# A change to a kernel

A Trainium2 kernel in raw Bass. Each change is traced through the code before it is run; then its result is given, and at the end why.

## The inputs

From the reference program:

~~~python
D_MODEL = 1024
BATCH = 1
SEQ = 256
DEPTH = 1
CHUNK = 64
N_HEADS_A = 16
HEAD_A = D_MODEL // N_HEADS_A
WIDTH_A = N_HEADS_A * HEAD_A
D_DECAY_LORA = 64
D_AAA_LORA = 64
D_GATE_LORA = 160
GN_EPS = 64e-5
SPLITS_A = (WIDTH_A, WIDTH_A, WIDTH_A, D_DECAY_LORA, D_AAA_LORA, D_GATE_LORA)
COLS_A = sum(SPLITS_A)
GMLP_CHUNK = 2 * CHUNK
N_GROUPS_B = 8
GROUP_B = 128
WIDTH_B = N_GROUPS_B * GROUP_B
LN_EPS = 1e-5
N_BRANCHES = 2
IN_COLS = COLS_A + 2 * WIDTH_B + N_BRANCHES * D_MODEL
N_EXPERTS = 32
TOP_K = 4
D_FF_EXPERT = D_MODEL
SWIGLU_LIMIT = 7.0
SWIGLU_ALPHA = 1.702
MOE_BLOCK = 128
RMS_EPS = 1e-5
kernel_name = "hybrid_rwkv7_gmlp_gated_moe_block"
_drawn_inputs = setup_inputs
def setup_inputs(seed: int = 0) -> dict:
    key = jax.random.key(seed)
    ks = jax.random.split(key, 32)
    L, D = DEPTH, D_MODEL
    f32 = jnp.float32
    def nrm(k, shape, scale):
        return jax.random.normal(k, shape, f32) * scale
    return {
        "x": jax.random.normal(ks[0], (BATCH, SEQ, D), f32),
        "norm1_g": 1.0 + nrm(ks[1], (L, D), 0.05),
        "w_in": nrm(ks[2], (L, D, IN_COLS), D ** -0.5),
        "b_gate": nrm(ks[3], (L, N_BRANCHES * D), 0.1),
        "time_mix": jax.random.uniform(ks[4], (L, COLS_A), f32),
        "w_decay_up": nrm(ks[5], (L, D_DECAY_LORA, WIDTH_A), D_DECAY_LORA ** -0.5),
        "w0": jax.random.uniform(ks[6], (L, WIDTH_A), f32, minval=-5.0, maxval=-1.0),
        "a_up": nrm(ks[7], (L, D_AAA_LORA, WIDTH_A), D_AAA_LORA ** -0.5),
        "a0": nrm(ks[8], (L, WIDTH_A), 0.1),
        "g_up": nrm(ks[9], (L, D_GATE_LORA, WIDTH_A), D_GATE_LORA ** -0.5),
        "k_k": 0.85 + nrm(ks[10], (L, WIDTH_A), 0.05),
        "k_a": 1.0 + nrm(ks[11], (L, WIDTH_A), 0.05),
        "r_k": nrm(ks[12], (L, WIDTH_A), 0.1),
        "gn_w": 1.0 + nrm(ks[13], (L, WIDTH_A), 0.05),
        "gn_b": nrm(ks[14], (L, WIDTH_A), 0.02),
        "ln_v_g": 1.0 + nrm(ks[15], (L, WIDTH_B), 0.05),
        "ln_v_b": nrm(ks[16], (L, WIDTH_B), 0.02),
        "w_spatial": nrm(ks[17], (L, N_GROUPS_B, GMLP_CHUNK, GMLP_CHUNK), GMLP_CHUNK ** -0.5),
        "b_spatial": 1.0 + nrm(ks[18], (L, N_GROUPS_B, GMLP_CHUNK), 0.1),
        "w_out": nrm(ks[19], (L, D, D), D ** -0.5),
        "norm2_g": 1.0 + nrm(ks[20], (L, D), 0.05),
        "w_router": nrm(ks[21], (L, D, N_EXPERTS), D ** -0.5),
        "b_router": nrm(ks[22], (L, N_EXPERTS), 0.01),
        "w_gate_up": nrm(ks[23], (L, N_EXPERTS, D, 2 * D_FF_EXPERT), D ** -0.5),
        "b_gate_up": nrm(ks[24], (L, N_EXPERTS, 2 * D_FF_EXPERT), 0.02),
        "w_down": nrm(ks[25], (L, N_EXPERTS, D_FF_EXPERT, D), D_FF_EXPERT ** -0.5),
        "b_down": nrm(ks[26], (L, N_EXPERTS, D), 0.02),
        "norm_f_g": 1.0 + nrm(ks[27], (D,), 0.05),
    }
def setup_inputs(seed=0):
    import zlib
    import numpy as np
    out = dict(_drawn_inputs(seed))
    spreads = {}
    factors = {'a0': 2.706, 'gn_b': 3.046, 'ln_v_b': 4.28, 'b_gate_up': 5.598, 'b_down': 6.461}
    for name, (base, spread) in spreads.items():
        noise = np.random.default_rng([zlib.crc32(name.encode()), seed]).standard_normal(out[name].shape)
        drawn = base * np.exp(spread * noise) if base else spread * noise
        out[name] = __import__('jax').numpy.asarray(drawn.astype(out[name].dtype))
    for name, factor in factors.items():
        out[name] = (out[name] * factor).astype(out[name].dtype)
    return out
~~~

## The kernel

This version passes the check below. Parts that the changes do not touch are left out, as marked.

~~~python
import numpy as np
import concourse.bass as bass
from concourse import mybir
from contextlib import ExitStack
T, D = 256, 1024
P = 128
KT = D // P
TB = T // P
HEADS, HD = 16, 64
CH = 64
NCH = T // CH
PAIRS = HEADS * NCH
# ... lines 13 to 24 left out
for _name, _n in (("mix_r", KT), ("mix_k", KT), ("mix_v", KT), ("mix_lora", 3),
                  ("w0", KT), ("a0", KT), ("k_k", KT), ("k_a", KT), ("r_k", KT),
# ... lines 27 to 32 left out
for _name, _n in (("vectors", HEAD), ("ident", P), ("before", P), ("ones", P), ("iota_slot", 2 * SLOTS), ("iota_exp", EXPERTS),
                  ("gmask", P), ("headones", P), ("causal", P), ("carry", T), ("half_ident", CH), ("centre", CH)):
# ... lines 35 to 48 left out
def swapped(a, axis=-1):
    a = np.moveaxis(np.asarray(a), axis, -1)
    a = a.reshape(*a.shape[:-1], KT, 2, HD)[..., ::-1, :].reshape(a.shape)
# ... lines 52 to 57 left out
    for (kind, i), (at, c0, n) in W_IN.items():
        flat[at:at + D * n].reshape(P, KT, n)[...] = w[:, c0:c0 + n].reshape(KT, P, n).transpose(1, 0, 2)
    return flat
def feature_columns(b_gate, time_mix, w0, a0, k_k, k_a, r_k, gn_w, gn_b, norm2_g):
    mix = time_mix[0]
    of = dict(mix_r=mix[0:D], mix_k=mix[D:2 * D], mix_v=swapped(mix[2 * D:3 * D]), mix_lora=np.concatenate([mix[3 * D:3 * D + 2 * P], np.tile(mix[3 * D + 2 * P:], 4)]),
              w0=w0[0], a0=a0[0], k_k=k_k[0], k_a=k_a[0], r_k=r_k[0], b_ga=swapped(b_gate[0, 0:D]), b_gb=swapped(b_gate[0, D:2 * D]),
# ... lines 65 to 70 left out
def constants(vectors):
# ... lines 72 to 75 left out
        at, n = CST[name]
# ... lines 77 to 81 left out
    put("headones", p // HD == j // HD)
    put("before", p < j)
    put("ones", 1.0)
# ... lines 85 to 88 left out
    put("half_ident", p % HD == np.arange(HD)[None, :])
    put("centre", (p % HD == np.arange(HD)[None, :]) - 1.0 / HD)
    return c
def build(nc, cst, x, xt, w_in, w_decay_up, a_up, g_up, ln_v_g, ln_v_b, w_spatial, b_spatial, w_out, w_router, b_router,
# ... lines 93 to 95 left out
    V, S, G, E = nc.vector, nc.scalar, nc.gpsimd, nc.tensor
    MUL, ADD, SUB = ALU.mult, ALU.add, ALU.subtract
    ctx = ExitStack()
    with ctx:
# ... lines 100 to 102 left out
        def at(name, off, cols, dt=fp32, parts=P):
            assert BASE + off + 4 * cols <= TOP, (name, off, cols)
            return nc.alloc_sbuf_tensor_at(name, [parts, cols], dt, offset=BASE + off)
        class Map:
            def __init__(self, lo, hi):
                self.at, self.hi = lo, hi
            def take(self, name, cols, dt=fp32, parts=P):
                t = at(name, self.at, cols, dt, parts)
                self.at += -(-4 * cols // 32) * 32
# ... lines 112 to 128 left out
        VC = at("VC", VREG, NCH * KT * HD)
# ... lines 130 to 136 left out
        sw = m1.take("sw", KT * T)
        sa = m1.take("sa", KT * T)
        zk = m1.take("zk", KT * T)
        upw = m1.take("upw", D)
        zl = [m1.take(f"zl{i}", T) for i in range(3)]
# ... lines 142 to 147 left out
        nk = m1.take("nk", KT * T)
        bf = [m1.take(f"bf{b}", 2 * T) for b in range(2)]
        sqb = [m1.take(f"sqb{b}", T) for b in range(2)]
# ... lines 151 to 168 left out
        zs = [at(f"zs{b}", FRONT + 45 * KB + 2 * KB * b, KT * HD) for b in range(2)]
        rb = at("rb", FRONT + 49 * KB, KT * HD)
        ub = at("ub", FRONT + 51 * KB, KT * HD)
        ysq = at("ysq", FRONT + 53 * KB, KT * HD)
        rd = at("rd", FRONT + 55 * KB, KT * HD)
        yn = [at(f"yn{q}", FRONT + 57 * KB + 2 * KB * q, KT * HD) for q in range(3)]
# ... lines 175 to 177 left out
        t1 = at("t1", FRONT + 67 * KB, KT * HD)
# ... lines 179 to 213 left out
        def C(name, rows=slice(0, P)):
            a, n = CST[name]
            return cs_[rows, a:a + n]
        def vcol(name, i=0):
            return vec[:, VEC[name][0] + i:VEC[name][0] + i + 1]
        scr_a = nc.dram_tensor("scr_a", [P, 32, 32], fp32).ap()
        scr_x = nc.dram_tensor("scr_x", [P, 32, 32], fp32).ap()
        ps = ctx.enter_context(nc.psum_tensor("ps", [P, 8 * 512], fp32))
        def bank(b, lo=0, n=512, parts=slice(0, P)):
            return ps[parts, 512 * b + lo:512 * b + lo + n]
        def sem(name):
            return ctx.enter_context(nc.semaphore(name))
        wa_full = [sem(f"wa_full{i}") for i in range(8)]
        names = ("act_ready aff_in at_done at_out b0_ready b_in bk_out bonus_done bv_ready cst_in csum_ready dec_ready "
# ... lines 228 to 230 left out
                 "mT_ready mT_rest m_ready mask_ready mixed neg_max nf_in npass_ready nrm_done nrm_log nrm_out "
                 "o_out og_ready oh_ready oht_done oht_out ones_set out_done pieces_read plast_out pos_done pos_moved proj_done "
                 "pv_done q_ready r_done r_out rd_ready rest_summed rk_done rn_ready s_done s_out sc_done sig_done sk_done "
                 "sp_done sp_out sq_ready ss_ready stored sumsq tk_done tr_done turned_in u_done u_out "
                 "lead_in lead_next_in n1_act n1_dve n1_pe turned_next_in turned_rest_in z_scaled "
                 "ug_ready up_done up_sig upw_in v_out var_done vc_out vn_ready w1_done w1_out wo_read wr_ready ws_in wst_ready "
                 "x1_ready x21_done x21_out x2_ps x_in x_st xrms xt_half xt_in xt_out y_done y_out yk_done "
                 "yn_ready ys_done ysl_out ysq_out z_copied ").split()
        sm = {n: sem(n) for n in names}
# ... lines 240 to 261 left out
        FILL = [["b6 s2 s3", "s4 s5 b7", "s6 s7"], ["a0 a1", "a2", "a3"], ["a4 a5", "a6", "a7"], ["", "", ""]]
# ... lines 263 to 281 left out
        def hrows(hh):
            return slice(HD * hh, HD * hh + HD)
# ... lines 284 to 343 left out
        def _(sp):
# ... lines 345 to 347 left out
            for i, (k0, k1) in enumerate(LEAD):
                sp.dma_start(xT0[:, (KT if i else 0) + k0 * T:KT + k1 * T], xt[:, (KT if i else 0) + k0 * T:KT + k1 * T]).then_inc(sm[("turned_in", "turned_next_in", "turned_rest_in")[i]], 16)
                for n in range(2):
                    cols = slice(k0 * P, k1 * P)
                    sp.dma_start(unit(n)[:, cols], w_in_block("a", n)[:, cols]).then_inc((sm["lead_in"], sm["lead_next_in"], unit_sem("a", n))[i], 16)
            sp.dma_start(cs_[:, 0:HEAD + P], cst[:, 0:HEAD + P]).then_inc(sm["head_in"], 16)
            for n, (c0, w) in enumerate(A_COLS):
# ... lines 355 to 358 left out
                if n == 4:
                    sp.dma_start(upw[0:LORA, :], w_decay_up[0]).then_inc(sm["upw_in"], 16)
                    sp.dma_start(upw[LORA:P, :], a_up[0]).then_inc(sm["upw_in"], 16)
# ... lines 362 to 444 left out
            pool.wait_ge(sm["feat_ready"], KT)
            pool.dma_start(wsr[:, :], w_spatial).then_inc(sm["ws_in"], 16)
            pool.dma_start(lng[:, :], ln_v_g[0].partition_broadcast(P)).then_inc(sm["aff_in"], 16)
            pool.dma_start(lnb[:, :], ln_v_b[0].partition_broadcast(P)).then_inc(sm["aff_in"], 16)
            pool.wait_ge(sm["x_st"], 16)
            pool.dma_start(gu1[:, :], g_up[0, 0:P, :]).then_inc(sm["gu_in"], 16)
            for i in range(2):
                pool.dma_start(gu2[32 * i:32 * i + 32, :], g_up[0, P:GLORA, :]).then_inc(sm["gu_in"], 16)
            pool.wait_ge(sm["sp_out"], GROUPS)
            pool.wait_ge(sm["x21_out"], 2)
            pool.dma_start(wr[:, :].rearrange("p (h j n) -> p h j n", h=2, j=4),
                           w_router[0].rearrange("(h p j) n -> p h j n", h=2, j=4)).then_inc(sm["late_in"], 16)
            pool.dma_start(br[:, :], b_router[0].partition_broadcast(P)).then_inc(sm["late_in"], 16)
            pool.dma_start(bd, b_down[0]).then_inc(sm["b_in"], 16)
            for q in range(2):
                pool.dma_start(bgu[32 * q:32 * q + 32, :], b_gate_up[0, :, D * q:D * (q + 1)]).then_inc(sm["b_in"], 16)
            pool.wait_ge(sm["lg_done"], TB)
            pool.dma_start(nf[0:1, :], norm_f_g.rearrange("(o n) -> o n", o=1)).then_inc(sm["nf_in"], 16)
        @block.scalar
        def _(act):
            act_ = S.activation
            own = Own(act)
            act.wait_ge(sm["eps_ready"], 1)
            act_(small[:, 63:64], small[:, 60:61], ACT.Sqrt).then_inc(sm["xrms"], 1)
            own("xrms")
            for i, (k0, k1) in enumerate(LEAD):
                act.wait_ge(sm[("turned_in", "turned_next_in", "turned_rest_in")[i]], 16)
                act_(xsq[:, k0 * T:k1 * T], xt_v[:, k0 * T:k1 * T], ACT.Square).then_inc(sm["n1_act"], 1)
            act.wait_ge(sm["n1_pe"], MEAN)
            act_(small[:, 2:2 + TB], bank(4, T, 32 * TB).rearrange("p (t n) -> p t n", n=32)[:, :, 0], ACT.Sqrt, bias=small[:, 60:61]).then_inc(sm["n1_act"], 1)
            act_(small[:, 63:64], small[:, 60:61], ACT.Tanh)
            def unshifted(n, dst, rows=P):
                act.wait_ge(sm["z_scaled"] if n < RAW else sm["proj_done"], n + 1)
                r = slice(0, rows)
                m_ = ([MIXES - 3, MIXES - 2, MIXES - 1] + [KT + c for c in range(KT)]
                      + [2 * KT * (i % 2) + i // 2 for i in range(2 * KT)])[n]
                act_(dst[r, :], (z_raw[n] if n < RAW else proj_slot(n))[r, :], ACT.Identity, scale=dvec[r, m_:m_ + 1]).then_inc(sm["z_copied"], 1)
# ... lines 482 to 489 stand in the diff
            act_(zl[0][0:LORA, :], zl[0][0:LORA, :], ACT.Tanh).then_inc(sm["lo_act"], 1)
            unshifted(1, zl[1])
            unshifted(2, zl[2])
            act.wait_ge(sm["mixed"], 3)
            act_(sg[:, 0:T], zl[1][:, :], ACT.Sigmoid).then_inc(sm["lo_act"], 1)
            act.wait_ge(sm["rest_summed"], 1)
            act_(sg[0:64, T:2 * T], bank(6, 0, T, slice(0, 64)), ACT.Sigmoid).then_inc(sm["lo_act"], 1)
            for c in range(KT):
                unshifted(KEYS + c, zk[:, c * T:(c + 1) * T])
# ... lines 499 to 508 stand in the diff
                act_(nk[:, c * T:(c + 1) * T], nk[:, c * T:(c + 1) * T], ACT.Exp, scale=-0.5).then_inc(sm["rn_ready"], 1)
            log_norms(0, KT - 2)
            inverse_norm(0)
            def turned_copies(c):
                act.wait_ge(sm["tr_done"], c + 1)
                act_(BK_v[:, c, 0, :, :], by_q(bank(6, 0, T)), ACT.Copy).then_inc(sm["bk_out"], 1)
                act.wait_ge(sm["tk_done"], c + 1)
                act_(BK_v[:, c, 1, :, :], by_q(bank(7, 0, T)), ACT.Copy).then_inc(sm["vc_out"], 1)
                act_(VC_v[:, :, c, :], by_q(bank(6, T, T)), ACT.Copy).then_inc(sm["vc_out"], 1)
            for c in range(KT):
                b = c % 2
                if c == 0:
                    act.wait_ge(sm["up_sig"], 2 * KT)
                if c >= 2:
                    act.wait_ge(sm["kp_ready"], c - 1)
                act_(kaff[b][:, :], sa[:, c * T:(c + 1) * T], ACT.Identity, scale=vcol("k_a", c), bias=dvec[:, MIXES + c:MIXES + c + 1]).then_inc(sm["kaff_ready"], 1)
                if c >= 2:
                    act.wait_ge(sm["feat_ready"], c - 1)
                unshifted(RV + 2 * c, zr[b])
                act.wait_ge(sm["csum_ready"], c + 1)
                if c == 0:
                    act.wait_ge(sm["ones_set"], 4)
                act_(dec_at(b, 1), by_q(csum[:, :]), ACT.Exp, scale=-KAPPA).then_inc(sm["dec_ready"], 1)
                act_(inv[b][:, :], csum[:, :], ACT.Exp, scale=KAPPA).then_inc(sm["dec_ready"], 1)
                if c >= 2:
                    act.wait_ge(sm["tr_done"], c - 1)
                    act.wait_ge(sm["bv_ready"], c - 1)
                unshifted(RV + 2 * c + 1, zv[b])
                act.wait_ge(sm["dec_ready"], 2 * c + 1)
                act_(plast[:, c * NCH:(c + 1) * NCH], dec[b][:, CH:NCH * (CH + 1):CH + 1], ACT.Copy).then_inc(sm["plast_out"], 1)
                if c + 1 < KT:
                    inverse_norm(c + 1)
                if c == 1:
                    log_norms(KT - 2, KT)
                if c:
                    turned_copies(c - 1)
            def value_gelu(m_):
# ... lines 546 to 551 left out
            def gate_sigmoid(t):
# ... lines 553 to 556 left out
                act_((sgb if kind == "b" else sga)[c % 2][:, :], f_slot(t), ACT.Sigmoid, bias=vcol("b_gb" if kind == "b" else "b_ga", c)).then_inc(sm["f_out"], 1)
# ... lines 558 to 561 left out
            for hh in range(2):
                for k in range(2):
                    lo, l0 = HD * hh + 32 * k, 64 * hh + 32 * k
# ... lines 565 to 574 left out
            for tb in range(TB):
                act.wait_ge(sm["ln_mean"], 2)
                act_(squares[:, :], vsb[:, tb * D:(tb + 1) * D], ACT.Square, bias=small[:, 324 + tb:325 + tb], accum_out=small[:, 326 + tb:327 + tb]).then_inc(sm["ln_var"], 1)
# ... lines 578 to 584 left out
            for hh in range(2):
                for k in range(2):
                    lo, l0 = HD * hh + 32 * k, 64 * hh + 32 * k
# ... lines 588 to 590 left out
            act_(small[:, 328:330], small[:, 326:328], ACT.Sqrt, scale=1.0 / D, bias=small[:, 61:62]).then_inc(sm["ln_root"], 1)
# ... lines 592 to 594 left out
            act_(xw[32:64, :], ps[32:64, 4 * 512:6 * 512], ACT.Copy).then_inc(sm["w1_out"], 1)
            gate_sigmoid(tile_no("b", 4))
            act.wait_ge(sm["x21_done"], 1)
            act_(GBs[0:32, :, 32:64], ps[0:32, 6 * 512:8 * 512].rearrange("p (s n) -> p s n", s=SYS), ACT.Copy).then_inc(sm["x21_out"], 1)
            gate_sigmoid(tile_no("b", 5))
            def inverse_deviation(q):
# ... lines 601 to 603 left out
                act_(rd[:, :], bank(3), ACT.Ln, scale=1.0 / HD, bias=small[:, 62:63]).then_inc(sm["gn_log"], 1)
                own("gn_log")
                act_(rd[:, :], rd[:, :], ACT.Exp, scale=-0.5).then_inc(sm["rd_ready"], 1)
            for q in range(NCH):
# ... lines 608 to 620 left out
                act_(ysq[:, :], bank(7), ACT.Square).then_inc(sm["ysq_out"], 1)
# ... lines 622 to 626 left out
            def x2_square(tb, half):
                act.wait_ge(sm["o_out"], 2 * tb + half + 1 + tb * half)
                act_(aT[:, :], x2p[:, tb * D + HALF * half:tb * D + HALF * (half + 1)], ACT.Square,
                     accum_out=small[:, 20 + 2 * tb + half:21 + 2 * tb + half]).then_inc(sm["sumsq"], 1)
                own("sumsq")
            def x2_root(tb):
                act.wait_ge(sm["ss_ready"], tb + 1)
                act_(small[:, 28 + tb:29 + tb], small[:, 21 + 2 * tb:22 + 2 * tb], ACT.Sqrt, scale=1.0 / D, bias=small[:, 26 + tb:27 + tb]).then_inc(sm["xrms"], 1)
                own("xrms")
            def exponent(tb):
                act.wait_ge(sm["neg_max"], tb + 1)
                e_ = slice(tb * EXPERTS, (tb + 1) * EXPERTS)
                act_(el[:, e_], lg[:, e_], ACT.Exp, bias=small[:, 30 + tb:31 + tb]).then_inc(sm["e_out"], 1)
# ... lines 640 to 645 left out
            act_(mT_v[:, :, 0:P], ps[:, 4 * 512:6 * 512].rearrange("p (k t) -> p k t", k=KT), ACT.Copy).then_inc(sm["mT_ready"], 1)
# ... lines 647 to 662 left out
            def moe(p, read_count=None):
                if read_count is None:
                    last_slots_out(p - 1)
                for e in range(EXPERTS + 1):
# ... lines 667 to 683 left out
                    if e < EXPERTS:
                        act.wait_ge(sm["gc_ready"], after(p, e + 1))
                        act_(sgm[:, :], gc[:, :], ACT.Sigmoid, scale=ALPHA).then_inc(sm["sig_done"], 1)
# ... lines 687 to 693 left out
            for tb in range(TB):
                act.wait_ge(sm["sc_done"], done * TB + tb)
                act_(x2p[:, 0:D], ps[:, 2 * tb * 512:(2 * tb + 2) * 512], ACT.Square, accum_out=small[:, 20 + tb:21 + tb]).then_inc(sm["sumsq"], 1)
                own("sumsq")
                act_(small[:, 22 + tb:23 + tb], small[:, 20 + tb:21 + tb], ACT.Sqrt, scale=1.0 / D, bias=small[:, 60:61]).then_inc(sm["xrms"], 1)
# ... lines 699 to 702 left out
        def _(dve):
            link, own = Chain(dve, dve_chain), Own(dve)
            ident_of_groups = C("ident").rearrange("p (j m) -> p m j", j=4)
# ... lines 706 to 713 left out
            for i, (k0, k1) in enumerate(LEAD):
                dve.wait_ge(sm[("turned_in", "turned_next_in", "turned_rest_in")[i]], 16)
                for k in range(k0, k1):
                    c_ = slice(k * T, (k + 1) * T)
                    V.tensor_scalar(hraw[:, c_], xt_v[:, c_], n1[:, k:k + 1], None, MUL).then_inc(sm["n1_dve"], 1)
                if i:
                    dve.wait_ge(sm["n1_act"], i + 1)
                    for k in range(k0, k1, 2):
                        link(V.tensor_tensor(xsq[:, 0:2 * T], xsq[:, 0:2 * T], xsq[:, k * T:(k + 2) * T], ADD))
            V.tensor_tensor(xsq[:, 2 * T:3 * T], xsq[:, 0:T], xsq[:, T:2 * T], ADD).then_inc(sm["n1_dve"], 1)
            dve.wait_ge(sm["head_in"], 16)
            first = VEC["mix_r"][0]
            V.tensor_scalar(dvec[:, 0:MIXES], vec[:, first:first + MIXES], -1.0, 1.0, MUL, ADD).then_inc(sm["dvec_ready"], 1)
            first = VEC["k_a"][0]
            V.tensor_scalar(dvec[:, MIXES:MIXES + KT], vec[:, first:first + KT], -1.0, 1.0, MUL, ADD).then_inc(sm["dvec_ready"], 1)
            for i in range(2):
                V.tensor_reduce(adder[:, 32 * i:32 * i + 32], ident_of_groups, AX.X, ADD).then_inc(sm["dvec_ready"], 1)
            dve.wait_ge(sm["n1_act"], len(LEAD) + 1)
            V.reciprocal(small[:, 4:4 + TB], small[:, 2:2 + TB]).then_inc(sm["n1_dve"], 1)
            dve.wait_ge(sm["n1_pe"], SPREAD_ROOTS)
            link(V.tensor_copy(roots[:, :], bank(4, 0, T)))
            def scaled(n):
                dve.wait_ge(sm["proj_done"], n + 1)
                V.tensor_tensor(z_raw[n][:, :], proj_slot(n), roots[:, :], MUL).then_inc(sm["z_scaled"], 1)
            def mix(n, dst, col):
                dve.wait_ge(sm["z_copied"], n + 1)
                V.scalar_tensor_tensor(dst[:, 1:T], (z_raw[n] if n < RAW else proj_slot(n))[:, 0:T - 1], col, dst[:, 1:T], MUL, ADD).then_inc(sm["mixed"], 1)
            for k in range(KT):
                c_ = slice(k * T, (k + 1) * T)
                V.tensor_tensor(hT[:, c_], hraw[:, c_], roots[:, :], MUL).then_inc(sm["h_ready"], 1)
                if k == 1:
                    scaled(0)
                elif k == 3:
                    mix(0, zl[0], vcol("mix_lora", 0))
                elif k == 4:
                    scaled(1)
                elif k == 5:
# ... lines 751 to 763 stand in the diff
                    V.tensor_tensor(dst[:, c, :, :], bank(b_).rearrange("p (q t) -> p q t", q=NCH),
                                    C("gmask").unsqueeze(1).to_broadcast([P, NCH, P]), MUL).then_inc(sm["gram_out"], 1)
            def bonus_values(c):
                dve.wait_ge(sm["bonus_done"], c + 1)
                V.tensor_tensor(XM_v[:, c, :], bank(3, 0, T), zv[c % 2][:, :], MUL).then_inc(sm["bv_ready"], 1)
            for c in range(KT):
                b = c % 2
# ... lines 771 to 777 stand in the diff
                    dve.wait_ge(sm["cst_in"], 16)
                V.tensor_tensor_scan(csum[:, :], C("carry"), sw[:, cols], 0.0, MUL, ADD).then_inc(sm["csum_ready"], 1)
                if c:
                    dve.wait_ge(sm["feat_ready"], c)
                dve.wait_ge(sm["kaff_ready"], c + 1)
                V.tensor_tensor(kp[:, :], zk[:, cols], kaff[b][:, :], MUL).then_inc(sm["kp_ready"], 1)
                dve.wait_ge(sm["rn_ready"], c + 1)
                V.scalar_tensor_tensor(kr[:, :], zk[:, cols], vcol("k_k", c), nk[:, cols], MUL, MUL).then_inc(sm["kr_ready"], 1)
                dve.wait_ge(sm["kp_ready"], c + 1)
                dve.wait_ge(sm["mixed"], RV + 2 * c + 1)
                if c >= 2:
                    dve.wait_ge(sm["bonus_done"], c - 1)
                V.scalar_tensor_tensor(qb[b][:, :], zr[b][:, :], vcol("r_k", c), kp[:, :], MUL, MUL).then_inc(sm["q_ready"], 1)
                dve.wait_ge(sm["kr_ready"], c + 1)
                V.tensor_tensor(b0[:, :], kr[:, :], sa[:, cols], MUL).then_inc(sm["b0_ready"], 1)
                dve.wait_ge(sm["dec_ready"], 2 * c + 2)
                if c >= 2:
                    dve.wait_ge(sm["tr_done"], c - 1)
                V.scalar_tensor_tensor(AR_v[:, c, :, 0:CH], by_q(kr[:, :]), -1.0, dec_at(b, 0), MUL, MUL)
                V.tensor_tensor(AR_v[:, c, :, CH:P], by_q(zr[b][:, :]), dec_at(b, 1), MUL)
                V.tensor_tensor(bf[b][:, T:2 * T], kp[:, :], inv[b][:, :], MUL)
                dve.wait_ge(sm["b0_ready"], c + 1)
                V.tensor_tensor(bf[b][:, 0:T], b0[:, :], inv[b][:, :], MUL).then_inc(sm["feat_ready"], 1)
                mix(RV + 2 * c + 1, zv[b], vcol("mix_v", c))
                if c:
                    gram_evac(c - 1)
                    bonus_values(c - 1)
            gram_evac(KT - 1)
            bonus_values(KT - 1)
            by_g = lambda a: a[:, :].rearrange("p (g i) -> p g i", g=GROUPS)
            xl_v = xl[:, :].rearrange("p (n s) -> p n s", n=32)
            al_v = al[:, :].rearrange("p (s t) -> p s t", s=32)
            link(V.memset(xl[:, :], 0.0))
            link(V.memset(xl[:, 0:1024:33], 1.0))
            dve.wait_ge(sm["ws_in"], 16)
            V.tensor_tensor(by_g(wst), by_g(wsr), C("causal").unsqueeze(1).to_broadcast([P, GROUPS, P]), MUL).then_inc(sm["wst_ready"], 1)
            dve.wait_ge(sm["lanes_ld"], 16)
# ... lines 815 to 846 left out
            def gate_a(c):
# ... lines 848 to 850 left out
                link(V.scalar_tensor_tensor(XM_v[:, c, :], XM_v[:, c, :], vcol("gn_b", c), GA_v[:, c, :], ADD, MUL))
# ... lines 852 to 854 left out
                V.tensor_scalar(GA_v[:, c, :], GA_v[:, c, :], vcol("gn_w", c), None, MUL).then_inc(sm["ga_ready"], 1)
# ... lines 856 to 864 left out
            for lo in (0, HD):
# ... lines 866 to 870 left out
            V.tensor_copy(xw[96:128, :], ps[96:128, 4 * 512:6 * 512]).then_inc(sm["w1_out"], 1)
# ... lines 872 to 874 left out
            V.tensor_copy(GBs[64:96, :, 32:64], ps[64:96, 6 * 512:8 * 512].rearrange("p (s n) -> p s n", s=SYS)).then_inc(sm["x21_out"], 1)
# ... lines 876 to 880 left out
            def state(q):
                dve.wait_ge(sm["s_done"], q + 1)
                new, old = zs[(q + 1) % 2], zs[q % 2]
                pl = plast_v[:, :, q].unsqueeze(2).to_broadcast([P, KT, HD])
# ... lines 885 to 939 left out
            def x2_last(pair):
                dve.wait_ge(sm["out_done"], 2 * TB)
                j = slice(2 * pair, 2 * pair + 2)
# ... lines 943 to 945 left out
            def turned_last(pair):
                dve.wait_ge(sm["x2_ps"], 4 + pair)
                V.tensor_copy(mT_v[:, 4 + 2 * pair:6 + 2 * pair, P:T], bank(5 - pair, 0, T).rearrange("p (k t) -> p k t", k=2)).then_inc(sm["mT_rest"], 1)
# ... lines 949 to 954 left out
            def top4(tb):
# ... lines 956 to 962 left out
                link(V.tensor_tensor(pk, C("iota_exp").unsqueeze(2).to_broadcast([P, EXPERTS, TOPK]),
# ... lines 964 to 978 left out
            def slots_of(pair, tb):
                for i in range(2):
                    e = 2 * pair + i
                    col = tb * EXPERTS + e
                    c0 = tb * 2 * SLOTS + i * SLOTS
                    last = V.tensor_scalar(oh[pair % 2][:, c0:c0 + SLOTS], C("iota_slot")[:, 0:SLOTS], posm[:, col:col + 1], small[:, 24 + tb:25 + tb],
# ... lines 985 to 1006 left out
            for pair in range(2):
                x2_last(pair)
            for pair in range(2):
                turned_last(pair)
# ... lines 1011 to 1014 left out
            def gathered(p, pair, half, b):
                dve.wait_ge(sm["ga_done"], p * EXPERTS + 2 * pair + half + 1)
                r = VROWS + 4 * half
                V.tensor_tensor(by_k(xT[pair % 2])[:, 4 * half:4 * half + 4, :], by_k(bank(b)),
# ... lines 1019 to 1027 left out
            def weighted_slots(e):
                for tb in range(TB):
                    i = tb * EXPERTS + e
                    last = V.tensor_scalar(og[e % 2][:, tb * P:(tb + 1) * P], C("iota_slot"), posm[:, i:i + 1], gate[:, i:i + 1],
                                           ALU.is_equal, MUL)
                last.then_inc(sm["og_ready"], 1)
            def moe(p, read_count=None):
# ... lines 1035 to 1050 left out
                for e in range(EXPERTS):
                    pair = e // 2 + 1
# ... lines 1053 to 1055 left out
                    if pair < EXPERTS // 2:
                        if e % 2 == 0:
                            if pair >= 2:
                                dve.wait_ge(sm["ga_done"], p * EXPERTS + 2 * pair - 2)
                            for tb in range(TB):
                                slots_of(pair, tb)
                        else:
                            gathered(p, pair, 0, MISC_BANK)
                            gathered(p, pair, 1, MISC_BANK)
# ... lines 1065 to 1068 left out
                    pairs = ps[:, GU_BANK * 512:(GU_BANK + 2) * 512].rearrange("p (f two) -> p two f", two=2)
# ... lines 1070 to 1088 left out
        def _(pe):
            mm, tr = E.matmul, E.transpose
            ident = C("ident")
# ... lines 1092 to 1106 left out
                lower = [(n, k) for k in range(4) for n in range(2)]
                for n, k in lower + [(n, k) for n in range(2) for k in range(4, KT)]:
                    pe.wait_ge(sm["n1_dve"], k + 1)
                    if (n, k) == (0, LEAD[0][0]):
                        pe.wait_ge(sm["lead_in"], 32)
                    elif (n, k) == (0, LEAD[1][0]):
                        pe.wait_ge(sm["lead_next_in"], 32)
                    elif k == LEAD[2][0]:
                        pe.wait_ge(unit_sem("a", n), unit_filled("a", n))
                    if (n, k) == (1, 5):
                        mean_square()
                    if (n, k) == (1, 7):
                        spread_roots()
                    last = mm(proj_slot(n), unit(n)[:, k * P:(k + 1) * P], raw[:, k, :], start=k == 0, stop=k == KT - 1)
                    if k == KT - 1:
                        last.then_inc(sm["proj_done"], 1)
            def project(n):
                w = A_COLS[n][1]
                pe.wait_ge(unit_sem("a", n), unit_filled("a", n))
                earlier = [m_ for m_ in range(n) if proj_bank(m_) == proj_bank(n)]
                if earlier and earlier[-1] < RAW:
                    pe.wait_ge(sm["z_scaled"], earlier[-1] + 1)
                elif earlier:
                    pe.wait_ge(sm["mixed"], earlier[-1] + 1)
                elif n == RV + 2:
                    pe.wait_ge(sm["up_sig"], 2 * KT)
                for k in range(KT):
                    if n == RAW:
                        pe.wait_ge(sm["h_ready"], k + 1)
                    if w == P:
                        o, start, stop = proj_slot(n), k == 0, k == KT - 1
                    else:
                        o, start, stop = proj_slot(n)[32 * (k % 4):32 * (k % 4) + 32, :], k < 4, k >= KT - 4
                    last = mm(o, unit(n % 8)[:, k * w:(k + 1) * w], (raw if n < RAW else hv)[:, k, :], start=start, stop=stop, skip_group_check=w < P)
                last.then_inc(sm["proj_done"], 1)
            def lora_up(c):
                if c == 0:
# ... lines 1144 to 1166 stand in the diff
                pe.wait_ge(sm["feat_ready"], c + 1)
                if c:
                    pe.wait_ge(sm["gram_out"], 2 * c)
                for q in range(NCH):
                    for w in range(2):
                        for hh in range(2):
                            last = mm(bank(4 + w, q * P, P, hrows(hh if w == 0 else 1 - hh)), part(w, q, hh), AR_v[hrows(hh), c, q, :], start=True, stop=True)
                last.then_inc(sm["gram_done"], 1)
                if c:
                    pe.wait_ge(sm["bk_out"], c)
                    pe.wait_ge(sm["vc_out"], 2 * c)
                pe.wait_ge(sm["mixed"], RV + 2 * c + 2)
                for q in range(NCH):
                    for hh in range(2):
                        mm(bank(6, q * HD, HD, hrows(hh)), part(0, q, hh), C("half_ident", hrows(hh)), start=True, stop=True)
                        last = mm(bank(7, q * HD, HD, hrows(hh)), part(1, q, 1 - hh), C("half_ident", hrows(1 - hh)), start=True, stop=True)
                last.then_inc(sm["tk_done"], 1)
                pe.wait_ge(sm["q_ready"], c + 1)
                if c:
                    pe.wait_ge(sm["bv_ready"], c)
                for q in range(NCH):
                    cols = slice(q * CH, (q + 1) * CH)
                    for hh in range(2):
                        turned = mm(bank(6, T + q * HD, HD, hrows(hh)), zv[b][hrows(hh), cols], C("centre", hrows(hh)), start=True, stop=True)
                        summed = mm(bank(3, q * CH, CH, hrows(1 - hh)), C("ones", hrows(hh))[:, 0:HD], qb[b][hrows(hh), cols], start=True, stop=True)
                turned.then_inc(sm["tr_done"], 1)
                summed.then_inc(sm["bonus_done"], 1)
            first_pair()
            for n in range(2, 4):
# ... lines 1196 to 1211 stand in the diff
            def value_chunk(m_):
                n, tb = m_ // 2, m_ % 2
                pe.wait_ge(unit_sem("v", n), unit_filled("v", n))
                if m_ == 0:
                    pe.wait_ge(sm["mixed"], NA)
                elif m_ == 3:
                    pe.wait_ge(sm["bv_ready"], KT)
                wv = unit(4 - 4 * n, 4).rearrange("p (k n) -> p k n", k=KT)
                for k in range(KT):
                    last = mm(bank(m_), hv[:, k, tb * P:(tb + 1) * P], wv[:, k, :], start=k == 0, stop=k == KT - 1)
                last.then_inc(sm["pv_done"], 1)
            def tile(t):
                j = t // 2
                pe.wait_ge(unit_sem("f", j), unit_filled("f", j))
                earlier = [s for s in range(t) if f_bank(s) == f_bank(t)]
                if earlier:
                    pe.wait_ge(sm["f_out"], earlier[-1] + 1)
                else:
                    pe.wait_ge(sm["v_out"], t + 1)
                wv = unit((2 * j + 4) % 8, 2).rearrange("p (k n) -> p k n", k=KT)
                for k in range(KT):
                    last = mm(f_slot(t), wv[:, k, P * (t % 2):P * (t % 2) + P], hv[:, k, :], start=k == 0, stop=k == KT - 1, skip_group_check=True)
                last.then_inc(sm["f_done"], 1)
            def with_x11():
                pe.wait_ge(sm["x1_ready"], 2)
                pe.wait_ge(sm["wst_ready"], 1)
                for s in range(SYS):
                    for lo in (0, HD):
                        last = mm(ps[lo + 32:lo + 64, 4 * 512 + 32 * s:4 * 512 + 32 * (s + 1)], GBs[lo:lo + 32, s, 32:64], xw[lo:lo + 32, 32 * s:32 * (s + 1)], start=True, stop=True)
                last.then_inc(sm["w1_done"], 1)
            def with_x22():
                pe.wait_ge(sm["w1_out"], 2)
                pe.wait_ge(sm["vc_out"], 2 * KT)
                for s in range(SYS):
                    for lo in (0, HD):
                        last = mm(ps[lo:lo + 32, 6 * 512 + 32 * s:6 * 512 + 32 * (s + 1)], xw[lo + 32:lo + 64, 32 * s:32 * (s + 1)], GBs[lo + 32:lo + 64, s, 32:64], start=True, stop=True)
                last.then_inc(sm["x21_done"], 1)
# ... lines 1249 to 1284 left out
            of_head = lambda c: slice(c * HD, (c + 1) * HD)
# ... lines 1286 to 1290 left out
            def rows_of_values(q):
# ... lines 1292 to 1295 left out
                def one(c, hh):
                    m = mm(bank(4, c * HD, HD, hrows(hh)), GK_v[hrows(1 - hh), c, q, 0:CH], VC_v[hrows(1 - hh), q, c, :], start=c == 0, stop=q == 0, skip_group_check=True)
# ... lines 1298 to 1300 left out
            def rows_of_state(q):
                pe.wait_ge(sm["s_out"], q)
                pe.wait_ge(sm["rk_done"], q)
                def one(c, hh):
                    m = mm(bank(4, c * HD, HD, hrows(hh)), AR_v[hrows(hh), c, q, 0:CH], zs[q % 2][hrows(hh), of_head(c)], start=False, stop=True, skip_group_check=True)
# ... lines 1306 to 1308 left out
            def solved(q):
# ... lines 1310 to 1314 left out
                def one(c, hh):
                    m = mm(bank(5, c * HD, HD, hrows(hh)), GB_v[hrows(hh), c, q, 0:CH], rb[hrows(hh), of_head(c)], start=True, stop=True)
# ... lines 1317 to 1319 left out
            def state_of_values(q):
# ... lines 1321 to 1324 left out
                def one(c, hh):
                    m = mm(bank(6, c * HD, HD, hrows(hh)), BK_v[hrows(1 - hh), c, 1, q, :], VC_v[hrows(1 - hh), q, c, :], start=c == 0, stop=False, skip_group_check=True)
# ... lines 1327 to 1329 left out
            def state_of_solved(q):
                pe.wait_ge(sm["u_out"], q + 1)
                pe.wait_ge(sm["sk_done"], q + 1)
                def one(c, hh):
                    m = mm(bank(6, c * HD, HD, hrows(hh)), BK_v[hrows(hh), c, 0, q, :], ub[hrows(hh), of_head(c)], start=False, stop=True, skip_group_check=True)
# ... lines 1335 to 1337 left out
            def outputs_of_values(q):
# ... lines 1339 to 1342 left out
                def one(c, hh):
                    m = mm(bank(7, c * CH, CH, hrows(1 - hh)), VC_v[hrows(1 - hh), q, c, :], GK_v[hrows(1 - hh), c, q, CH:P], start=q == 0 and c == 0, stop=False, skip_group_check=True)
# ... lines 1345 to 1347 left out
            def outputs_of_state(q):
                pe.wait_ge(sm["y_out"], q)
                pe.wait_ge(sm["ysq_out"], q)
                def one(c, hh):
                    m = mm(bank(7, c * CH, CH, hrows(1 - hh)), zs[q % 2][hrows(hh), of_head(c)], AR_v[hrows(hh), c, q, CH:P], start=c == 0, stop=False, skip_group_check=True)
# ... lines 1353 to 1355 left out
            def outputs_of_solved(q):
                pe.wait_ge(sm["u_out"], q + 1)
                pe.wait_ge(sm["yk_done"], q + 1)
                def one(c, hh):
                    m = mm(bank(7, c * CH, CH, hrows(1 - hh)), ub[hrows(hh), of_head(c)], GB_v[hrows(hh), c, q, CH:P], start=False, stop=True, skip_group_check=True)
# ... lines 1361 to 1363 left out
            def variances(q):
# ... lines 1365 to 1370 left out
                mm(bank(3), C("headones"), ysq[:, :], start=True, stop=True).then_inc(sm["var_done"], 1)
# ... lines 1372 to 1430 left out
            def turn_x2(tb, half):
# ... lines 1432 to 1434 left out
                for k in range(4 * half, 4 * half + 4):
                    last = tr(ps[:, 4 * 512 + k * P:4 * 512 + (k + 1) * P], x2p[:, tb * D + k * P:tb * D + (k + 1) * P], ident)
                last.then_inc(sm["x2_ps"], 1)
            def turn_last(pair):
                pe.wait_ge(sm["o_out"], 4 + pair)
                pe.wait_ge(sm["mT_ready"], 1 + pair)
                for i in range(2):
                    k = 4 + 2 * pair + i
                    last = tr(bank(5 - pair, i * P, P), x2p[:, D + k * P:D + (k + 1) * P], ident)
# ... lines 1444 to 1467 left out
            mm(bank(6, 64, EXPERTS), C("before"), m0, start=True, stop=True)
            mm(bank(6, 96, EXPERTS), C("ones"), m0, start=True, stop=False, skip_group_check=True).then_inc(sm["pos_done"], 1)
# ... lines 1470 to 1481 left out
            def last_positions():
                pe.wait_ge(sm["mask_ready"], 2)
                mm(bank(6, 96, EXPERTS), C("before"), m1_, start=False, stop=True, skip_group_check=True).then_inc(sm["pos_done"], 1)
            def gather(pair, k, b, tbs):
                for tb in tbs:
                    last = mm(bank(b, (k % 4) * 2 * SLOTS, 2 * SLOTS), x2p[:, tb * D + k * P:tb * D + (k + 1) * P], oh[pair % 2][:, tb * 2 * SLOTS:(tb + 1) * 2 * SLOTS],
# ... lines 1488 to 1508 left out
            def bias(e):
# ... lines 1510 to 1570 left out
            def moe(p, read_count=None):
                first_pass = read_count is not None
                xt_of = lambda pair, half: p * EXPERTS + 2 * pair + half + 1
# ... lines 1574 to 1585 left out
                for e in range(EXPERTS):
                    pair = e // 2 + 1
                    if first_pass and e == 1:
                        pe.wait_ge(sm["oh_ready"], xt_of(pair, 1))
                        for k_ in range(4):
                            gather(pair, k_, MISC_BANK, range(TB))
                    if e or not first_pass:
                        pe.wait_ge(sm["gu_read"], after(p, e))
                    for k in range(KT):
# ... lines 1595 to 1602 left out
                        gathering = e % 2 and pair < EXPERTS // 2
                        if gathering and k == 0 and not (first_pass and e == 1):
                            pe.wait_ge(sm["oh_ready"], xt_of(pair, 1))
                            if e > 1:
                                pe.wait_ge(sm["oht_out"], after(p, e - 1))
                            for k_ in range(4):
                                gather(pair, k_, MISC_BANK, range(TB))
                        if k == (6 if first_pass and e == 0 else 2):
                            if first_pass and e == 0:
                                pe.wait_ge(sm["b_in"], 16 * 3)
                            bias(e)
                            if e:
                                if e % 2 == 0:
                                    pe.wait_ge(sm["xt_out"], xt_of(e // 2, 1))
                                elif gathering:
                                    pe.wait_ge(sm["xt_out"], xt_of(pair, 0))
# ... lines 1619 to 1622 left out
                        if gathering and k == 5:
                            pe.wait_ge(sm["oht_out"], after(p, e))
                            for k_ in range(4, KT):
                                gather(pair, k_, MISC_BANK, range(TB))
                        if first_pass and e == 2 and k == 0:
                            pe.wait_ge(sm["xt_out"], xt_of(1, 1))
                            mm(bank(MISC_BANK, 0, EXPERTS), C("ones"), m0, start=True, stop=False)
                            mm(bank(MISC_BANK, 0, EXPERTS), C("ones"), m1_, start=False, stop=True).then_inc(sm["pos_done"], 1)
# ... lines 1631 to 1639 left out
                        if first_pass and e in SPREAD and k == 4:
# ... lines 1641 to 1643 left out
                            mm(bank(MISC_BANK), C("ones", slice(0, 1)), nf[0:1, HALF * half:HALF * (half + 1)], start=True, stop=True).then_inc(sm["late_ps"], 1)
# ... lines 1645 to 1661 left out
def kernel(**inputs):
# ... lines 1663 to 1666 left out
    columns = ("b_gate", "time_mix", "w0", "a0", "k_k", "k_a", "r_k", "gn_w", "gn_b", "norm2_g")
# ... lines 1668 to 1683 left out
~~~

## The check

Each version is built for the chip and then run in the instruction-level simulator with its race detector on. The run must end, and the outputs must be finite and agree with the reference within bounds. A version can fail by a data race, a semaphore race, a deadlock, NaN or inf, wrong values, a read of memory that it has not written, or a refusal by the build. The simulator fills memory that was never written with NaN and refuses most reads of bytes that still belong to an earlier tile.

## Change 1, to the kernel above

~~~diff
--- before.py
+++ after.py
@@ -482,8 +482,8 @@
             def lora_sigmoids(c):
                 act.wait_ge(sm["up_done"], c + 1)
                 cols = slice(c * T, (c + 1) * T)
-                act_(sw[:, cols], bank(2 + 2 * (c % 2), 0, T), ACT.Sigmoid, bias=vcol("w0", c)).then_inc(sm["up_sig"], 1)
-                act_(sa[:, cols], bank(3 + 2 * (c % 2), 0, T), ACT.Sigmoid, bias=vcol("a0", c)).then_inc(sm["up_sig"], 1)
+                act_(sw[:, cols], bank(2, 0, T), ACT.Sigmoid, bias=vcol("w0", c)).then_inc(sm["up_sig"], 1)
+                act_(sa[:, cols], bank(3, 0, T), ACT.Sigmoid, bias=vcol("a0", c)).then_inc(sm["up_sig"], 1)
             act.wait_ge(sm["dvec_ready"], 2)
             unshifted(0, zl[0])
             act.wait_ge(sm["mixed"], 1)
@@ -499,10 +499,14 @@
                 lora_sigmoids(c)
                 act.wait_ge(sm["mixed"], KEYS + c + 1)
                 if c >= 2:
-                    act.wait_ge(sm["nrm_done"], c - 1)
-                act_(sqb[c % 2][:, :], zk[:, c * T:(c + 1) * T], ACT.Square, scale=vcol("k_k", c)).then_inc(sm["sq_ready"], 1)
+                    act.wait_ge(sm["nrm_done"], c // 2)
+                if c % 2:
+                    for hh in range(2):
+                        act_(sqb[1][hrows(1 - hh), :], zk[hrows(hh), c * T:(c + 1) * T], ACT.Square, scale=vcol("k_k", c)[hrows(hh), :]).then_inc(sm["sq_ready"], 1)
+                else:
+                    act_(sqb[0][:, :], zk[:, c * T:(c + 1) * T], ACT.Square, scale=vcol("k_k", c)).then_inc(sm["sq_ready"], 1)
             def log_norms(c0, c1):
-                act.wait_ge(sm["nrm_out"], c1)
+                act.wait_ge(sm["nrm_out"], c1 // 2)
                 act_(nk[:, c0 * T:c1 * T], nk[:, c0 * T:c1 * T], ACT.Ln).then_inc(sm["nrm_log"], 1)
                 own("nrm_log")
             def inverse_norm(c):
@@ -751,13 +755,13 @@
                     scaled(2)
             for i in range(1, 3):
                 mix(i, zl[i], vcol("mix_lora", i))
-            def square_norm(c):
-                dve.wait_ge(sm["nrm_done"], c + 1)
-                V.tensor_scalar(nk[:, c * T:(c + 1) * T], bank(6, 0, T), 1e-24, None, ALU.max).then_inc(sm["nrm_out"], 1)
+            def square_norm(pair):
+                dve.wait_ge(sm["nrm_done"], pair + 1)
+                V.tensor_scalar(nk[:, 2 * pair * T:2 * (pair + 1) * T].rearrange("p (b n) -> p b n", b=2), ps[:, 4 * 512:6 * 512].rearrange("p (b n) -> p b n", b=2)[:, :, 0:T], 1e-24, None, ALU.max).then_inc(sm["nrm_out"], 1)
             for c in range(KT):
                 mix(KEYS + c, zk[:, c * T:(c + 1) * T], vcol("mix_k", c))
-                if c:
-                    square_norm(c - 1)
+                if c and c % 2 == 0:
+                    square_norm(c // 2 - 1)
             def gram_evac(c):
                 dve.wait_ge(sm["gram_done"], c + 1)
                 for b_, dst in ((4, GB_v), (5, GK_v)):
@@ -771,7 +775,7 @@
                 cols = slice(c * T, (c + 1) * T)
                 mix(RV + 2 * c, zr[b], vcol("mix_r", c))
                 if c == 0:
-                    square_norm(KT - 1)
+                    square_norm(KT // 2 - 1)
                 if c:
                     dve.wait_ge(sm["dec_ready"], 2 * c)
                 if c == 0:
@@ -1144,23 +1148,26 @@
                     pe.wait_ge(sm["lo_act"], 1)
                     pe.wait_ge(sm["z_scaled"], RAW)
                     pe.wait_ge(sm["upw_in"], 32)
-                if c >= 2:
-                    pe.wait_ge(sm["up_sig"], 2 * (c - 1))
+                if c:
+                    pe.wait_ge(sm["up_sig"], 2 * c)
                 for b_, rows in ((2, slice(0, LORA)), (3, slice(LORA, P))):
-                    last = mm(bank(b_ + 2 * (c % 2), 0, T), upw[rows, c * P:(c + 1) * P], zl[0][rows, :], start=True, stop=True)
+                    last = mm(bank(b_, 0, T), upw[rows, c * P:(c + 1) * P], zl[0][rows, :], start=True, stop=True)
                 last.then_inc(sm["up_done"], 1)
             def add_rest():
                 pe.wait_ge(sm["mixed"], 3)
                 pe.wait_ge(sm["dvec_ready"], 4)
                 mm(bank(6, 0, T, slice(0, 64)), adder, zl[2][:, :], start=True, stop=True).then_inc(sm["rest_summed"], 1)
-            def key_norms(c):
-                pe.wait_ge(sm["sq_ready"], c + 1)
-                if c == 0:
+            def key_norms(pair):
+                pe.wait_ge(sm["sq_ready"], 3 * (pair + 1))
+                if pair == 0:
                     pe.wait_ge(sm["lo_act"], 3)
                     pe.wait_ge(sm["cst_in"], 16)
-                if c:
-                    pe.wait_ge(sm["nrm_out"], c)
-                mm(bank(6, 0, T), C("headones"), sqb[c % 2][:, :], start=True, stop=True).then_inc(sm["nrm_done"], 1)
+                else:
+                    pe.wait_ge(sm["nrm_out"], pair)
+                for hh in range(2):
+                    mm(bank(4, 0, T, hrows(hh)), C("ones", hrows(hh))[:, 0:HD], sqb[0][hrows(hh), :], start=True, stop=True)
+                    last = mm(bank(5, 0, T, hrows(hh)), C("ones", hrows(1 - hh))[:, 0:HD], sqb[1][hrows(1 - hh), :], start=True, stop=True)
+                last.then_inc(sm["nrm_done"], 1)
             def products(c):
                 b = c % 2
                 part = lambda w, q, hh: bf[b][hrows(hh), w * T + q * CH:w * T + (q + 1) * CH]
@@ -1196,16 +1203,15 @@
                 project(n)
             lora_up(0)
             add_rest()
-            lora_up(1)
             for c in range(1, KT):
                 project(KEYS + c)
-                key_norms(c - 1)
-                if c + 1 < KT:
-                    lora_up(c + 1)
+                lora_up(c)
+                if c % 2 == 0:
+                    key_norms(c // 2 - 1)
             for c in range(KT):
                 project(RV + 2 * c)
                 if c == 0:
-                    key_norms(KT - 1)
+                    key_norms(KT // 2 - 1)
                 project(RV + 2 * c + 1)
                 if c:
                     products(c - 1)
~~~

### Trace

1. Hunks in order.
 - `lora_sigmoids`: every c reads PSUM banks 2 and 3; odd c used 4 and 5.
 - Key squares (ACT): the `nrm_done` wait becomes `c // 2`; odd c writes `sqb[1]` in two halves, 64 rows crosswise; `sq_ready` becomes 3 per pair.
 - `log_norms`: the `nrm_out` wait becomes `c1 // 2`.
 - `square_norm` (DVE): per pair, reads banks 4 and 5 into 512 columns of `nk`; called at c = 2, 4, 6 and at c = 0 of the next loop.
 - `lora_up` (PE): banks 2 and 3 only, waits `up_sig` 2c.
 - `key_norms` (PE): per pair, four 64x64 matmuls on `ones` into banks 4 and 5; bank 6 no longer used.
 - PE call order: `lora_up(c)` after `project(KEYS + c)`; `key_norms` after even c.

2. Single-buffered LoRA banks. `if c: pe.wait_ge(sm["up_sig"], 2 * c)`: each `lora_sigmoids` gives two increments, so at c = 1 the value 2 means both reads of c = 0 finished; at c = 4 it needs 8; at c = 7 it needs 14. ACT waits `up_done` c + 1, attached to the bank 3 matmul. The Trainium skill's TensorE page says matmuls complete in program order, so bank 2 is complete too. No ACT read of banks 2 or 3 overlaps a PE write there.

3. Do projections use bank 2 or 3 in this span? `proj_bank` is left out. The earlier code wrote banks 2 and 3 for even c among the same projections. `key_norms(3)` waits `sq_ready` 12, which ACT raises after all its `lora_sigmoids`, and it comes earlier on PE than `project(RV + 2)`; that wait covers the last read of 2 and 3. The bonus matmuls in bank 3 come later on PE than it.

4. Crosswise squares. For c = 1: hh = 0 reads `zk` rows 0..63 and writes `sqb[1]` rows 64..127; hh = 1 does the reverse. Together all 128 rows are written. The scale `vcol("k_k", c)[hrows(hh), :]` starts on the input's partitions. Is a shifted output legal? Start partitions are 0 and 64, with 64 rows inside SBUF. The Trainium skill gives each operand its own start address, with dim 0 stepping one row, so input and output need not share a start. `vcol` returns an access pattern and `unshifted` already slices such patterns by rows.

5. Operands of `key_norms`. Bank 4 rows hh: `ones` rows hh, 64 columns, times `sqb[0]` rows hh: the sum over head hh of the even block. Bank 5 rows hh: `ones` rows 1-hh times `sqb[1]` rows 1-hh, which hold squares of `zk` rows hh. So bank 5 rows hh carry head hh of the odd block, the sum `headones` formed. Both operands of each matmul start at the same partition. All eight combinations of bank and quadrant are written before the read.

6. PSUM tile hazards. Row tiles 0 and 64 both write bank 4. Could they collide? hh = 0 writes quadrants 0 and 1, hh = 1 quadrants 2 and 3. The Trainium skill's PSUM page quotes AWS warning against different row tiles in one bank at once, while its measured collision is for one bank and one quadrant. In `products`, the bank 4 matmuls with `hrows(hh)` on both sides form the same arrangement. `start=True` clears bits per bank and quadrants, and nothing accumulates across these groups. The quadrants stay apart.

7. `ones` is a constant. Is it loaded? The sync queue's `head_in` copy covers only `HEAD + P` columns, `vectors` and `ident`; the rest is behind `cst_in`. `key_norms(0)` waits `cst_in` 16 before the first use, as it did for `headones`.

8. `sq_ready` counts. c = 0 gives 1, c = 1 gives 2, total 3; `key_norms(0)` waits 3. Pair 1 waits 6, pair 3 waits 12 = 4 x 3. All increments come from ACT in queue order, so 3(pair + 1) cannot be met early. Reuse of `sqb`: c = 2 and 3 wait `nrm_done` 1, c = 4 and 5 wait 2, c = 6 and 7 wait 3. `nrm_done` sits on the last of four matmuls, and in-order completion covers the other three.

9. `square_norm` shapes. Pair 0: output `nk` columns 0..511 viewed [128, 2, 256]; input `ps` columns 2048..3071 viewed [128, 2, 512], cut to [:, :, 0:256]. Shapes match, and block 2 x pair + 1 comes from bank 5, the odd block. One PSUM tensor input on VectorE is allowed, and the Trainium skill says trn2 can read several PSUM banks with one instruction. `key_norms(pair)` waits `nrm_out` = pair before overwriting.

10. First use of banks 4 and 5. Bank 4 earlier held the mean values and the spread roots, read by ACT's Sqrt and by `V.tensor_copy(roots[:, :], bank(4, 0, T))`. `lora_up(0)` waits `z_scaled` 3; those DVE products read `roots` and follow the copy. `key_norms(0)` is later on PE. The earlier code wrote banks 4 and 5 at `lora_up(1)` behind that same wait, and again at `lora_up(3)` with projections 0 to 5 already issued, so no live projection can be sitting in the first half of bank 4 or 5.

11. Last use of banks 4 and 5 against `products(0)`, which writes grams there. It waits `feat_ready` 1. On DVE, `square_norm(3)` precedes the scan, `kp`, `kr` and the feature product that raises `feat_ready`. The Trainium skill calls VectorE strict FIFO, and `kp_ready`, `kr_ready` and `b0_ready` waits lie between on DVE. Also at c = 0 the `kr` step waits `rn_ready`. The read precedes the increment.

12. Bank 6 lost its key-norm traffic. `add_rest` writes it; ACT's third `lo_act` follows the read. `key_norms(0)` still waits `lo_act` 3, earlier on PE than the transposes into bank 6. No wait was lost.

13. Deadlock, first trips. PE: project 3, `lora_up(0)`, `add_rest`, project 4, `lora_up(1)` (needs `up_sig` 2 from ACT c = 0). ACT c = 0 needs `proj_done` 4, `up_done` 1, then `mixed` 4; no `nrm_done`. c = 1 sigmoids need `up_done` 2. PE c = 2: project 5, `lora_up(2)` needs `up_sig` 4, given by ACT c = 1; `key_norms(0)` needs `sq_ready` 3, also c = 1. ACT c = 2: copies projection 5, sigmoids, `mixed` 6 from DVE's mix, which comes before `square_norm(0)`; then `nrm_done` 1. All already supplied or ahead.

14. Middle and last trips. PE c = 4: `up_sig` 8 from ACT c = 3; `key_norms(1)` needs `sq_ready` 6 (ACT c = 3) and `nrm_out` 1 (DVE c = 2). DVE c = 4 mixes projection 7 before waiting `nrm_done` 2. ACT c = 7 needs `nrm_done` 3, from PE c = 6. `log_norms(0, 6)` waits `nrm_out` 3, given by DVE at c = 6. PE then does project 11 and `key_norms(3)`: `sq_ready` 12, `nrm_out` 3. DVE's c = 0 waits `z_copied` for projection 11, done by ACT after `inverse_norm(0)`, which needs only `nrm_out` 3; then `square_norm(3)` takes `nrm_done` 4. `log_norms(6, 8)` waits `nrm_out` 4, the final total. No cycle.

15. Old totals elsewhere? A left-out wait on `nrm_done`, `nrm_out` or `sq_ready` reaching 8 would now hang or release early; no printed line has one.

16. Nothing found fails. The riskiest new access is the write of grams into banks 4 and 5 after `square_norm(3)` reads them; `pe.wait_ge(sm["feat_ready"], c + 1)` closes it through DVE's queue order. The crosswise squares match the crosswise matmuls row for row. The forecast is a pass, with residual risk in the left-out lines.

Verdict before the run: it passes the check (chance of passing: 87 in 100).

### Result

The version passed the check.

## Why change 1 passed

A near version failed with a data race:

~~~text
PsumBankConflict: PSUM bank conflict (core 0): PE WRITE(ps) and the earlier PE WRITE(ps) both use PSUM bank 6, partitions 0-31, and nothing orders them: the earlier instruction is PE instruction #65 and engine PE is only synchronized with PE instructions through #54. PSUM collision: two Tensor Engine matmuls from different row tiles (stationary operands at SBUF partitions 0 and 64, tiling mode 64x64) write the same PSUM bank quadrant (partitions 0-63 and 0-63) without ordering. The PE array runs different row tiles of one tiling mode concurrently; on trn2 this is NRT error 1004 (PSUM_COLLISION) at 4 or more fp32 columns per matmul and silently wrong sums at 1-2 columns.
[cut]
~~~

From that version to this one:

~~~diff
--- before.py
+++ after.py
@@ -483,6 +483,6 @@
                 act.wait_ge(sm["up_done"], c + 1)
                 cols = slice(c * T, (c + 1) * T)
-                act_(sw[:, cols], bank(2 + 2 * (c % 2), 0, T), ACT.Sigmoid, bias=vcol("w0", c)).then_inc(sm["up_sig"], 1)
-                act_(sa[:, cols], bank(3 + 2 * (c % 2), 0, T), ACT.Sigmoid, bias=vcol("a0", c)).then_inc(sm["up_sig"], 1)
+                act_(sw[:, cols], bank(2, 0, T), ACT.Sigmoid, bias=vcol("w0", c)).then_inc(sm["up_sig"], 1)
+                act_(sa[:, cols], bank(3, 0, T), ACT.Sigmoid, bias=vcol("a0", c)).then_inc(sm["up_sig"], 1)
             act.wait_ge(sm["dvec_ready"], 2)
             unshifted(0, zl[0])
@@ -758,5 +758,5 @@
             def square_norm(pair):
                 dve.wait_ge(sm["nrm_done"], pair + 1)
-                V.tensor_scalar(nk[:, 2 * pair * T:2 * (pair + 1) * T], bank(6), 1e-24, None, ALU.max).then_inc(sm["nrm_out"], 1)
+                V.tensor_scalar(nk[:, 2 * pair * T:2 * (pair + 1) * T].rearrange("p (b n) -> p b n", b=2), ps[:, 4 * 512:6 * 512].rearrange("p (b n) -> p b n", b=2)[:, :, 0:T], 1e-24, None, ALU.max).then_inc(sm["nrm_out"], 1)
             for c in range(KT):
                 mix(KEYS + c, zk[:, c * T:(c + 1) * T], vcol("mix_k", c))
@@ -1149,8 +1149,8 @@
                     pe.wait_ge(sm["z_scaled"], RAW)
                     pe.wait_ge(sm["upw_in"], 32)
-                if c >= 2:
-                    pe.wait_ge(sm["up_sig"], 2 * (c - 1))
+                if c:
+                    pe.wait_ge(sm["up_sig"], 2 * c)
                 for b_, rows in ((2, slice(0, LORA)), (3, slice(LORA, P))):
-                    last = mm(bank(b_ + 2 * (c % 2), 0, T), upw[rows, c * P:(c + 1) * P], zl[0][rows, :], start=True, stop=True)
+                    last = mm(bank(b_, 0, T), upw[rows, c * P:(c + 1) * P], zl[0][rows, :], start=True, stop=True)
                 last.then_inc(sm["up_done"], 1)
             def add_rest():
@@ -1166,6 +1166,6 @@
                     pe.wait_ge(sm["nrm_out"], pair)
                 for hh in range(2):
-                    mm(bank(6, 0, T, hrows(hh)), C("ones", hrows(hh))[:, 0:HD], sqb[0][hrows(hh), :], start=True, stop=True)
-                    last = mm(bank(6, T, T, hrows(hh)), C("ones", hrows(1 - hh))[:, 0:HD], sqb[1][hrows(1 - hh), :], start=True, stop=True)
+                    mm(bank(4, 0, T, hrows(hh)), C("ones", hrows(hh))[:, 0:HD], sqb[0][hrows(hh), :], start=True, stop=True)
+                    last = mm(bank(5, 0, T, hrows(hh)), C("ones", hrows(1 - hh))[:, 0:HD], sqb[1][hrows(1 - hh), :], start=True, stop=True)
                 last.then_inc(sm["nrm_done"], 1)
             def products(c):
@@ -1204,11 +1204,9 @@
             lora_up(0)
             add_rest()
-            lora_up(1)
             for c in range(1, KT):
                 project(KEYS + c)
+                lora_up(c)
                 if c % 2 == 0:
                     key_norms(c // 2 - 1)
-                if c + 1 < KT:
-                    lora_up(c + 1)
             for c in range(KT):
                 project(RV + 2 * c)
~~~

The likeliest break was two row tiles meeting in one PSUM quadrant. `key_norms` now uses 64-row stationaries. For bank 4 both operands take `hrows(hh)`; for bank 5 the stationary takes `hrows(1 - hh)` and the output `hrows(hh)`. So in each bank, row tile 0 writes one pair of quadrants and row tile 64 the other; within a bank no quadrant is written from both.

The near version put both blocks in bank 6: `bank(6, 0, T, hrows(hh))` from rows `hrows(hh)` and `bank(6, T, T, hrows(hh))` from rows `hrows(1 - hh)`. Partitions 0-63 of that bank were then written from stationaries at 0 and at 64, with no wait between. Disjoint columns do not help. The message names just this: bank 6, partitions 0-63 both times, stationaries at 0 and 64. The rule stands in the message and on the Trainium skill's PSUM page.

Banks 4 and 5 are free because `lora_up` now stays in banks 2 and 3, kept safe by `pe.wait_ge(sm["up_sig"], 2 * c)`. Before `products` writes grams into 4 and 5, `pe.wait_ge(sm["feat_ready"], c + 1)` follows the last `square_norm`.

On a chip. No chip run of this version is shown, and a pass in the simulator leaves that open.

The trace in hindsight. The forecast was right; step 6 decided it, with step 5's row map, though it did not contrast one shared bank with two.

Step 9's "block 2 x pair + 1 comes from bank 5, the odd block" holds, and its 512 columns recount correctly. Step 13's "project 3, `lora_up(0)`, `add_rest`, project 4" and step 14's 6, 8 and 12 also recount. 

Step 3 leaned on the left-out `proj_bank`, step 10 on the same for banks 4 and 5, and step 15 on unprinted waits; the pass settles these for the simulator.

To carry over. When matmuls are split into row tiles, list for each PSUM bank and quadrant which stationary start partitions write it; two different ones of one tiling mode with no wait or drain between collide even in disjoint columns, while separate banks or quadrants do not.
